# A change to a kernel

A Trainium2 kernel in raw Bass. Each change is traced through the code before it is run; then its result is given, and at the end why.

## The inputs

From the reference program:

~~~python
D_MODEL = 1024
BATCH = 1
SEQ = 512
DEPTH = 1
LRU_WIDTH = 512
LRU_BLOCKS = 8
LRU_BD = LRU_WIDTH // LRU_BLOCKS
LRU_C = 8.0
CONV_W = 4
DIFF_HEADS = 4
DIFF_HD = 64
DIFF_QBLK = 128
SWA_HEADS = 8
SWA_KV_HEADS = 2
SWA_GROUP = SWA_HEADS // SWA_KV_HEADS
SWA_HD = 64
WINDOW = 128
SWA_BLK = WINDOW
N_BRANCHES = 3
BRANCH_WIDTH = 512
REL_BUCKETS = 32
REL_MAX_DIST = 128
N_ATTN_HEADS = DIFF_HEADS + SWA_HEADS
N_EXPERTS = 32
TOP_K = 4
D_FF = 1024
SWIGLU_LIMIT = 7.0
SWIGLU_ALPHA = 1.702
MOE_BLK = 128
NORM_EPS = 1e-6
NEG_INF = -1e30
IN_SPLITS = (LRU_WIDTH, LRU_WIDTH,
             DIFF_HEADS * 2 * DIFF_HD, DIFF_HEADS * 2 * DIFF_HD, DIFF_HEADS * 2 * DIFF_HD,
             SWA_HEADS * SWA_HD, SWA_KV_HEADS * SWA_HD, SWA_KV_HEADS * SWA_HD,
             N_BRANCHES * D_MODEL)
IN_WIDTH = sum(IN_SPLITS)
DN_HEADS = 8
DN_HEAD_DIM = 64
DN_WIDTH = DN_HEADS * DN_HEAD_DIM
DN_CONV = 3
DN_CHUNK = 64
ATT_GROUPS = ((128, 1), (512, 4), (2048, 16))
N_GROUPS = 3
def setup_inputs(seed=0):
    out = dict(first_inputs(seed))
    for name, value in second_inputs(seed + 1).items():
        if name != "x":
            out[name + "_2"] = value
    return out
def setup_inputs(seed=0):
    import zlib
    import numpy as np
    out = dict(_drawn_inputs(seed))
    spreads = {}
    factors = {'norm_mix': 5.698,
     'norm_ffn': 2.866,
     'conv_b': 3.281,
     'lru_ba': 8.0,
     'lru_bx': 8.0,
     'diff_qnorm': 8.0,
     'diff_knorm': 8.0,
     'diff_lambda': 4.247,
     'diff_subln': 38.121,
     'swa_qnorm': 8.0,
     'swa_knorm': 8.0,
     'swa_sinks': 200.0,
     'b_router': 14.574,
     'b1': 8.0,
     'b2': 42.304,
     'dn_out_norm_w_2': 21.092,
     'attn_q_norm_w_2': 23.759,
     'attn_k_norm_w_2': 22.407,
     'norm2_w_2': 6.488}
    for name, (base, spread) in spreads.items():
        noise = np.random.default_rng([zlib.crc32(name.encode()), seed]).standard_normal(out[name].shape)
        drawn = base * np.exp(spread * noise) if base else spread * noise
        out[name] = jnp.asarray(drawn.astype(out[name].dtype))
    for name, factor in factors.items():
        out[name] = (out[name] * factor).astype(out[name].dtype)
    return out
~~~

## The kernel

This version passes the check below. Parts that the changes do not touch are left out, as marked.

~~~python
from contextlib import ExitStack, contextmanager
import math
import numpy as np
import concourse.bass as bass
from concourse import mybir
F32 = mybir.dt.float32
U32 = mybir.dt.uint32
I32 = mybir.dt.int32
F32R = mybir.dt.float32r
ACT = mybir.ActivationFunctionType
ALU = mybir.AluOpType
AX = mybir.AxisListType
P = 128
T = 512
TT = T // P
D = 1024
DK = D // P
# ... lines 18 to 22 left out
E = 32
TOPK = 4
DFF = 1024
# ... lines 26 to 118 left out
    for name, (_, n) in COLS.items():
# ... lines 120 to 129 left out
    at = -(-nc.sbuf_base // 32) * 32
    full = stack.enter_context(nc.sbuf_tensor(name, shape, F32))
    return full, nc.alloc_sbuf_tensor_at(name + "_part", shape, F32R, offset=at)
def product(nc, out, x, y, start, stop, gives=None):
    first = nc.tensor.matmul(out, x[0], y[0], start=start, stop=False)
# ... lines 135 to 138 left out
class WeightRing:
    def __init__(self, nc, ctx):
        self.nc = nc
        self.buf, self.part = twin(nc, ctx, "weight_ring", [P, 12, UNIT_F])
        self.loaded = [ctx.enter_context(nc.semaphore(f"weights_loaded{s}")) for s in range(8)]
# ... lines 144 to 176 left out
        for _ in range(n):
# ... lines 178 to 222 left out
def build(nc, a, out):
    ctx = ExitStack()
    with ctx:
        dma_ok = ctx.enter_context(nc.allow_non_contiguous_dma(reason="weight tiles are strided"))
        ring = WeightRing(nc, ctx)
        def sb(stack, name, shape, dt=F32):
            return stack.enter_context(nc.sbuf_tensor(name, shape, dt))
        x_tok, x_part = twin(nc, ctx, "x_tok", [P, TT, D])
        xn_tok, xn_part = twin(nc, ctx, "xn_tok", [P, TT, D])
        cols = sb(ctx, "cols", [P, NCOLS])
        const_w = sum(n for _, n in CONST_W)
        const = sb(ctx, "const", [P, const_w])
        small = sb(ctx, "small", [P, 64])
        ps = ctx.enter_context(nc.psum_tensor("ps", [P, 8, 512], F32))
        K = {}
        at = 0
# ... lines 239 to 241 left out
        ident, head_sum, ones = K["ident"], K["head_sum"], K["ones"]
# ... lines 243 to 246 left out
        def stage(*names):
            with ExitStack() as s:
                sems = [s.enter_context(nc.semaphore(n)) for n in names]
                with nc.Block() as block:
                    yield [block] + sems
                nums = [x.num for x in sems]
                nc.all_engine_barrier(sems_to_clear=range(min(nums), max(nums) + 1))
# ... lines 254 to 258 left out
        ring.slots = 4
# ... lines 260 to 267 left out
        ring.add_pair(wide(w_in, 2560), DK, 512, by_rows=False)
# ... lines 269 to 310 left out
        gate_rows = sb(first_block, "gate_rows", [P, 2, D])
        def reset_ring():
            nums = [s.num for s in ring.loaded + [ring.used, ring.rounded, ring.split]]
            nc.all_engine_barrier(sems_to_clear=range(min(nums), max(nums) + 1))
# ... lines 315 to 327 left out
            def _(sp):
                sp.dma_start(c_raw, a["columns"][:, 0:DK]).then_inc(c_loaded, 16)
                for c in range(DK):
                    sp.dma_start(ring.buf[:, 4 + c, :], w_ada[P * c:P * c + P, 0:2048]).then_inc(tile_loaded[c], 16)
                    if c == 1:
                        sp.dma_start(cols[:, :], a["columns"]).then_inc(small_loaded, 16)
                for t in range(TT):
                    sp.dma_start(x_tok[:, t, :], a["x"][0, P * t:P * t + P, :]).then_inc(x_loaded[t], 16)
                sp.wait_ge(c_loaded, 16)
                sp.wait_ge(cond_ready, 1)
                ring.load(sp, 2)
# ... lines 339 to 357 left out
            def _(pe):
                pe.wait_ge(const_loaded, 16)
                for b in range(16):
                    pe.wait_ge(mod_summed, b // 8 + 1)
                    last = nc.tensor.matmul(ps[:, 0, b:b + 1], mod_sum[:, P * b:P * b + P], ones[:, 0:1], start=True, stop=True)
                last.then_inc(picked, 1)
# ... lines 364 to 410 left out
        NORM = ["norm_summed", "norm_rooted", "norm_rows", "norm_turned", "norm_full", "norm_odd", "norm_hi", "norm_lo"]
# ... lines 412 to 464 left out
        xn_flat = xn_tok[:, :, :].rearrange("p t d -> p (t d)")
        def chan(buf, at_, n=BC, w=T):
# ... lines 467 to 927 left out
        def stream(hT, elements, batches, units, order, sq, factors, v_turn, stats, s_buf, p_turned, sub=None, merge=None, side=None, lse_of=None, mods=None):
# ... lines 929 to 950 left out
            with stage("group_ready", "bank_free0", "bank_free1", "squared", "summed", "rooted", "factors_ready", "spread_ready",
# ... lines 952 to 1155 left out
                def _(act):
# ... lines 1157 to 1269 left out
                    def round_weights():
                        act.wait_ge(weights_ready, 1)
                        nc.scalar.activation(lse_of["parts"][0:8], lse_of["turned"], ACT.Copy).then_inc(shares_rounded, 1)
# ... lines 1273 to 1312 left out
                def _(dve):
# ... lines 1314 to 1444 left out
                    def split_weights():
                        dve.wait_ge(shares_rounded, 1)
                        nc.vector.tensor_tensor(lse_of["parts"][32:40], lse_of["turned"], lse_of["parts"][0:8], ALU.subtract).then_inc(shares_split, 1)
# ... lines 1448 to 1503 left out
        def merge_elements(elements, sources, gates_first=()):
            unit = max([e["unit"] for e in elements], default=-1) + 1
            first = []
# ... lines 1507 to 1578 left out
        order = lay_out(elements, batches, units, subs=[4 * h + 3 for h in range(4)], room_after=("weigh", 15), out_after=("evict", 15),
                        gate_after=("scale", 2, 1), mods=8, after=[[("evict", 15)], [("sub_mul", 3), ("score", 23)], [("read", 23)]])
# ... lines 1581 to 1596 left out
                def _(sp):
                    ring.load(sp, 6 * NB)
# ... lines 1599 to 1667 left out
                def _(sp):
                    if load_x is not None:
                        sp.dma_start(x_tok[:, :, :], load_x.rearrange("(t p) d -> p t d", p=P)).then_inc(x_loaded, 16)
                    for dst, src in more:
                        sp.dma_start(dst, src).then_inc(more_loaded, 16)
                    ring.load(sp, 4)
                    if more:
                        sp.wait_ge(more_loaded, 16 * len(more))
# ... lines 1676 to 1694 left out
                def _(act):
                    for k in range(DK):
                        nc.scalar.activation(hi[:, k, :], full[:, k, :], ACT.Copy).then_inc(rounded, 1)
                    for j in range(2):
                        ring.ahead("act", act, first_unit + 2 * j + 2)
                        for t in range(TT):
                            act.wait_ge(x_ready, 4 * j + t + 1)
                            nc.scalar.activation(ring.buf[:, 11 - 4 * j, 512 * t:512 * t + 512], x_tok[:, t, 512 * j:512 * j + 512], ACT.Square,
                                                 accum_out=small[:, 4 * j + t:4 * j + t + 1])
# ... lines 1704 to 1735 left out
        slot_hot = sb(moe, "slot_hot", [P, TOPK * TT, P])
# ... lines 1737 to 1777 stand in the diff
                    sp.wait_ge(h_ready, t + 1)
# ... lines 1779 to 1790 stand in the diff
                    if k >= 4:
# ... lines 1792 to 1795 left out
                def turn_back(t):
                    if t >= 2:
                        pe.wait_ge(h_ready, t - 1)
# ... lines 1799 to 1817 left out
                pe.wait_ge(chosen_ready, 1)
                nc.tensor.matmul(ps[:, 1, 0:E * TT + E], K["before"], chosen[:, :, :].rearrange("p t e -> p (t e)"), start=True, stop=False)
                nc.tensor.matmul(ps[:, 1, 0:E * TT + E], ones, chosen_before[:, :, :].rearrange("p t e -> p (t e)"), start=False, stop=True)\
                    .then_inc(places_ready, 1)
                pe.wait_ge(rows_made, 2 * TOPK)
                for j in range(TOPK * TT):
                    pe.wait_ge(slots_ready, j + 1)
# ... lines 1825 to 1836 stand in the diff
                norm_root(act, True)
                round_first(0)
                round_first(1)
                for k in range(0, DK, 2):
                    act.wait_ge(norm_turned, k + 1)
                    nc.scalar.activation(hfT[:, k, :], ps[:, k % 4, :], ACT.Identity, scale=mod_cols[:, 32 + k:33 + k],
                                         bias=mod_cols[:, 24 + k:25 + k]).then_inc(hf_even, 1)
                    if k in (2, 4):
                        round_first(1 + k // 2)
                act.wait_ge(turned_logits, 1)
                nc.scalar.activation(logits_t[:, :], ps[0:E, 4, :], ACT.Copy).then_inc(logits_copied, 1)
                for t in range(TT):
                    act.wait_ge(h_turned, t + 1)
                    nc.scalar.activation(h_out[:, t, :], h_banks(t), ACT.Copy).then_inc(h_ready, 1)
                act.wait_ge(hot_made, 1)
                for j in range(TOPK):
# ... lines 1853 to 1862 stand in the diff
                nc.vector.scalar_tensor_tensor(mod_cols[:, 32:40], mod_cols[:, 32:40], 1.0, col("norm_ffn", 0, 8), ALU.add, ALU.mult)
# ... lines 1864 to 1919 left out
                for j in range(TOPK * TT):
                    nc.vector.tensor_scalar(slot_hot[:, j, :], K["slot_iota"], slot_of[:, j // TT, j % TT:j % TT + 1], None, ALU.is_equal)\
                        .then_inc(slots_ready, 1)
                nc.vector.tensor_copy(most[:, :], small[:, 12:13])
                for j in range(TOPK):
                    nc.vector.tensor_tensor(placed[:, j], hot[:, j], logits[:, :, :], ALU.mult)
                dve.drain()
# ... lines 1927 to 1934 stand in the diff
                nc.vector.reciprocal(small[:, 4:4 + TT], small[:, 0:TT])
                dve.drain()
                nc.vector.tensor_tensor(soft[:, :, :], soft[:, :, :], small[:, 4:4 + TT].unsqueeze(2).to_broadcast([P, TT, TOPK]), ALU.mult)
                dve.drain()
                for j in range(TOPK):
                    nc.vector.tensor_tensor(placed[:, j], hot[:, j], soft[:, :, j:j + 1].to_broadcast([P, TT, E]), ALU.mult)
# ... lines 1941 to 1963 stand in the diff
            class Turn:
                def __init__(self, r, k, e, s):
                    self.first, self.last = s == 0, s == 12 * E - 4
# ... lines 1967 to 2005 left out
            def meet(eng, count):
                eng.drain()
                eng.nop().then_inc(joined, 1)
                eng.wait_ge(joined, count)
# ... lines 2010 to 2015 left out
# ... lines 2016 to 2022 stand in the diff
                def load_b1(e):
                    row = b1[e:e + 1, :] if isinstance(e, int) else b1[bass.ds(e, 1), :]
                    for r in range(2):
                        sp.dma_start(b1_full[r:P:32, :], row.rearrange("e (n f) -> (e n) f", n=4)).then_inc(b1_loaded, 16)
# ... lines 2027 to 2058 left out
                    each_turn(sp, prologue, turn)
# ... lines 2060 to 2070 stand in the diff
                def one_round(r):
                    if rounds:
                        pool.wait_ge(table_read, r + 1)
# ... lines 2074 to 2094 left out
            def on_tensor(pe):
# ... lines 2096 to 2100 left out
                def up(t):
# ... lines 2102 to 2107 left out
                    for k in range(DK):
                        h = t.half(k)
                        w_hi, w_lo = hi_half(h), lo_half(h)
                        x_hi, x_lo = xg_hi[:, k, :], xg_lo[:, k, :]
                        pe.wait_ge(w_split, h[0] + 1)
                        for n in range(4):
# ... lines 2114 to 2119 stand in the diff
                        pe.wait_ge(b2_added, 4)
                    for m in range(4):
# ... lines 2122 to 2125 left out
                        for k in range(2):
                            x_hi, x_lo = (x[:, 2 * m + k, :] for x in (hid_hi, hid_lo))
                            for n in range(2):
                                f = slice(512 * n, 512 * n + 512)
                                last = product(nc, ps[:, 6 + n, :], (x_hi, x_lo), (w_hi[:, k, f], w_lo[:, k, f]),
# ... lines 2131 to 2141 stand in the diff
                        if j == 0:
                            pe.wait_ge(hot_ready, t.block)
                        last = nc.tensor.matmul(ps[:, 5, 0:2 * E], slot_hot[:, j, :], hot_row[:, j // TT, j % TT].rearrange("p a e -> p (a e)"),
# ... lines 2145 to 2163 stand in the diff
                        turn_inputs(1 - t.parity, t.nth_after)
                    if not t.first:
# ... lines 2166 to 2177 left out
            def on_scalar(act):
# ... lines 2179 to 2191 left out
                def read_out(t):
                    buf = 1 - t.parity
                    act.wait_ge(y_free, t.i)
                    act.wait_ge(used, t.half(3 if t.last else 11)[0] + (1 + free0))
                    nc.scalar.activation(y_out[:, buf, :], ps[:, 6:8, :].rearrange("p b n -> p (b n)"), ACT.Copy).then_inc(y_read, 1)
                def prologue(t):
                    round_b1(t.i)
                    if rounds:
                        for o in range(4):
                            round_half(t, o)
# ... lines 2202 to 2207 stand in the diff
                            act.wait_ge(turned, t.i * 2 + (s - 1))
                            nc.scalar.activation(hid_hi[:, 4 * s:4 * s + 4, :],
                                                 ps[:, 4 + s, :].rearrange("p (c n) -> p c n", c=4), ACT.Copy).then_inc(hid_rounded, 1)
                    if not t.last:
# ... lines 2212 to 2215 left out
                        for s in range(2):
                            act.wait_ge(glu_ready, t.i * 2 + (s + 1))
                            half = slice(512 * s, 512 * s + 512)
                            nc.scalar.activation(glu[:, half], glu[:, half], ACT.Gelu_apprx_sigmoid).then_inc(act_ready, 1)
                        if t.more:
                            round_inputs(t.i + 2)
                        if not t.first:
                            for o in range(12, 16):
                                round_half(t, o)
# ... lines 2225 to 2235 stand in the diff
                    dve.wait_ge(w_rounded, h[0] + 1)
                    nc.vector.tensor_tensor(lo_half(h), full_half(h), hi_half(h), ALU.subtract).then_inc(w_split, 1)
                def split_b1(n):
                    dve.wait_ge(b1_rounded, n + 2)
                    nc.vector.scalar_tensor_tensor(b1_parts[:, :], b1_full[:, :], K["b1_low"], b1_parts[:, :], ALU.mult, ALU.subtract)\
                        .then_inc(b1_ready, 1)
                def split_inputs(n):
                    for s in range(2):
                        dve.wait_ge(xg_rounded, n * 2 + (s - 1))
                        last = nc.vector.tensor_tensor(xg_lo[:, 4 * s:4 * s + 4, :], ps[:, 4 + s, :].rearrange("p (c n) -> p c n", c=4),
                                                       xg_hi[:, 4 * s:4 * s + 4, :], ALU.subtract)
# ... lines 2247 to 2253 stand in the diff
                        nc.vector.tensor_scalar(slot_of[:, :, :], slot_of[:, :, :], -float(P), None, ALU.add)
                        dve.drain()
                        for j in range(TOPK * TT):
                            nc.vector.tensor_scalar(slot_hot[:, j, :], K["slot_iota"], slot_of[:, j // TT, j % TT:j % TT + 1], None, ALU.is_equal)
                        dve.drain().then_inc(hot_ready, 1)
                        dve.wait_ge(table_ready, t.block)
                        dve.wait_ge(y_free, t.i + 2)
# ... lines 2261 to 2268 stand in the diff
                        for o in range(4):
                            split_half(t, o)
                    else:
# ... lines 2272 to 2278 stand in the diff
                            dve.wait_ge(hid_rounded, t.i * 2 + (s - 1))
                            nc.vector.tensor_tensor(hid_lo[:, 4 * s:4 * s + 4, :],
                                                    ps[:, 4 + s, :].rearrange("p (c n) -> p c n", c=4),
                                                    hid_hi[:, 4 * s:4 * s + 4, :], ALU.subtract).then_inc(hid_ready, 1)
# ... lines 2283 to 2288 stand in the diff
                        for s in range(2):
                            pairs = ps[:, 2 * s:2 * s + 2, :].rearrange("p b (n two) -> p b n two", two=2)
                            half = slice(512 * s, 512 * s + 512)
                            nc.vector.tensor_scalar(glu[:, half].rearrange("p (b n) -> p b n", b=2), pairs[:, :, :, 0], LIMIT, None,
                                                    ALU.min).then_inc(glu_ready, 1)
# ... lines 2294 to 2301 stand in the diff
                            half = slice(512 * s, 512 * s + 512)
                            dve.wait_ge(act_ready, t.i * 2 + (s + 1))
                            nc.vector.scalar_tensor_tensor(lin[:, half], lin[:, half], 1.0, glu[:, half], ALU.add, ALU.mult)\
# ... lines 2305 to 2310 left out
                with when_needed(dve):
# ... lines 2312 to 2319 stand in the diff
        pass_sems = ["hot_ready", "table_ready", "table_read", "x_turned", "xg_rounded", "xg_ready", "up_read",
# ... lines 2321 to 2336 stand in the diff
                sp.wait_ge(y_stored[0], 16 * (E // 2 - 1))
                sp.wait_ge(y_stored[1], 16 * (E // 2 - 2))
                sp.dma_start(y_of[0], rows_of(0)).then_inc(first_rows, 16)
                sp.wait_ge(halves_used, 12 * E - 4)
                sp.wait_ge(y_stored[1], 16 * (E // 2 - 1))
                sp.dma_start(y_of[1], rows_of(1)).then_inc(second_rows, 16)
# ... lines 2343 to 2346 left out
                for t in range(TT):
                    sp.dma_start(y_of[3][:, t, :], rows_of(3)[:, t, :]).then_inc(last_rows[t], 16)
                sp.wait_ge(second_added, 1)
                for u, (tile, dims) in enumerate(first_tiles):
                    sp.dma_start(ring.view(ring.buf, u, dims), tile).then_inc(tiles_loaded, 16)
# ... lines 2352 to 2365 stand in the diff
                    act.wait_ge(x_ready, t + 1)
# ... lines 2367 to 2372 stand in the diff
                dve.wait_ge(first_rows, 16)
# ... lines 2374 to 2402 left out
        ring.limit = None
# ... lines 2404 to 2451 left out
            def _(sp):
                for _ in range(2):
                    ring.landed_before(sp)
                sp.dma_start(x_mid.rearrange("(t p) d -> p t d", p=P), x_tok[:, :, :]).then_inc(x_stored, 16)
                sp.dma_start(w_ab, w_in2[:, 2048:2080].rearrange("(k p) n -> p k n", p=P)).then_inc(ab_loaded, 16)
                sp.dma_start(masks[:, :, :], a["joins"].rearrange("p (m i) -> p m i", i=HD)).then_inc(ab_loaded, 16)
                ring.load(sp, 8)
                sp.wait_ge(ab_loaded, 32)
                sp.wait_ge(x_stored, 16)
# ... lines 2461 to 2661 left out
        joined, kbg = room[8:10], room[10:12]
# ... lines 2663 to 2976 left out
            def _(sp):
                ring.load(sp, 2)
            @block.tensor
            def _(pe):
                for n, t in enumerate(tiles_in_order):
                    pe.wait_ge(rows_ready, n + 1)
                    for c in range(BC):
                        last = nc.tensor.transpose(ps[:, 4 + n, P * c:P * c + P], v_tok[:, t, P * c:P * c + P], ident)
                    last.then_inc(turned, 1)
            @block.scalar
            def _(act):
                for pair in tile_pairs:
                    nc.scalar.activation(v_tok[:, pair, :], dn_out[:, pair, :], ACT.Square).then_inc(squared, 1)
                act.wait_ge(sums_ready, 1)
                nc.scalar.activation(roots, sums, ACT.Sqrt, scale=1.0 / HD, bias=col("eps")).then_inc(rooted, 1)
                ring.ahead("act", act, first_unit)
                for n, t in enumerate(tiles_in_order):
                    act.wait_ge(turned, n + 1)
                    act.wait_ge(rows_ready, TT)
                    nc.scalar.activation(dn_out[:, :, P * t:P * t + P], ps[:, 4 + n, :].rearrange("p (c n) -> p c n", c=BC), ACT.Copy)
# ... lines 2997 to 3081 left out
        order = lay_out(elements, batches, units, out_after=("evict", 23), after=[[], [("w_sum",)]], lse=True)
# ... lines 3083 to 3100 left out
            def _(sp):
                ring.load(sp, FFC)
# ... lines 3103 to 3180 left out
            def _(pe):
                for j in range(ND):
                    w = ring.take(pe)
                    pe.wait_ge(hid_split, j + 1)
                    for t in range(TT):
                        for h in range(2):
                            for k in range(2):
                                tok = slice(P * t, P * t + P)
                                last = product(nc, ps[:, 2 * t + h, :], (hid_hi2[:, j % 4, k, tok], actT_lo[:, 2 * j + k, tok]),
                                               cols_of(w, k, 512 * h, 512), j == 0 and k == 0, j == ND - 1 and k == 1)
                        if j == ND - 1:
                            last.then_inc(down_ready, 1)
                    if j < ND - 1:
                        last.then_inc(ring.used, 1)
            @block.scalar
            def _(act):
                for j in range(ND):
                    if j >= 4:
                        act.wait_ge(ring.used, first_down - ring.base + j - 3)
                    nc.scalar.activation(hid_hi2[:, j % 4], actT[:, 2 * j:2 * j + 2, :], ACT.Copy).then_inc(hid_rounded, 1)
                    ring.ahead("act", act, first_down + j + 1)
            @block.vector
            def _(dve):
                for j in range(ND):
                    dve.wait_ge(hid_rounded, j + 1)
                    nc.vector.tensor_tensor(actT_lo[:, 2 * j:2 * j + 2, :], actT[:, 2 * j:2 * j + 2, :], hid_hi2[:, j % 4], ALU.subtract)\
                        .then_inc(hid_split, 1)
                    ring.ahead("dve", dve, first_down + j + 1)
                for t in range(TT):
                    dve.wait_ge(down_ready, t + 1)
                    nc.vector.tensor_tensor(x_tok[:, t, :], x_tok[:, t, :], ps[:, 2 * t:2 * t + 2, :].rearrange("p b n -> p (b n)"),
                                            ALU.add).then_inc(rows_ready, 1)
            @block.sync
            def _(sp):
                ring.load(sp, ND)
                for t in range(TT):
                    sp.wait_ge(rows_ready, t + 1)
                    sp.dma_start(out[0, P * t:P * t + P, :], x_tok[:, t, :]).then_inc(stored, 16)
                sp.wait_ge(stored, 16 * TT)
# ... lines 3220 to 3230 left out
    order = [0, 1, 2, 3] + [4 + 4 * g + j for g in range(2) for j in SWA_ORDER]
# ... lines 3232 to 3253 left out
~~~

## The check

Each version is built for the chip and then run in the instruction-level simulator with its race detector on. The run must end, and the outputs must be finite and agree with the reference within bounds. A version can fail by a data race, a semaphore race, a deadlock, NaN or inf, wrong values, a read of memory that it has not written, or a refusal by the build. The simulator fills memory that was never written with NaN and refuses most reads of bytes that still belong to an earlier tile.

## Change 1, to the kernel above

~~~diff
--- before.py
+++ after.py
@@ -1737,41 +1737,49 @@
         h_rows = nc.dram_tensor("h_rows", (T, D), F32).ap()
         x_rows = sb(moe, "gathered_rows", [P, 2, D])
         y_rows = nc.dram_tensor("y_rows", (TOPK * T, D), F32).ap()
-        router = ctx.enter_context(ExitStack())
-        hfT = sb(router, "hfT", [P, DK, T])
-        logits_t = sb(router, "logits_turned", [E, T])
-        logits = sb(router, "logits", [P, TT, E])
-        w_router = sb(router, "w_router_rows", [P, DK, E])
-        b2_sb = sb(router, "b2_rows", [E, D])
-        chosen = sb(router, "chosen", [P, TT + 1, E])
-        chosen_before = sb(router, "chosen_before", [P, TT + 1, E])
-        weight_te = sb(router, "weight_te", [P, TT, E])
-        hot = sb(router, "hot", [P, TOPK, TT, E])
-        placed = sb(router, "placed", [P, TOPK, TT, E])
-        top = sb(router, "top", [P, TT, 8])
-        top_at = sb(router, "top_at", [P, TT, 8], U32)
-        top_atf = sb(router, "top_atf", [P, TT, 8])
-        pairs_at = sb(router, "pairs_at", [P, TT, 4])
-        weight_et, bias_rows2 = xn_flat[0:E, 0:T], xn_flat[0:E, T:T + D]
+        experts = ctx.enter_context(ExitStack())
+        xg_hi = sb(experts, "gathered_hi", [P, DK, P], F32R)
+        xg_lo = sb(experts, "gathered_lo", [P, DK, P], F32R)
+        b1_pick = sb(experts, "b1_pick", [P, 1], F32R)
+        b1_full = sb(experts, "b1_full", [P, 512])
+        b1_parts = sb(experts, "b1_parts", [P, 512], F32R)
+        glu = sb(experts, "glu", [P, DFF])
+        lin = sb(experts, "lin", [P, DFF])
+        hid_hi = sb(experts, "hidden_hi", [P, DK, P], F32R)
+        hid_lo = sb(experts, "hidden_lo", [P, DK, P], F32R)
+        y_out = sb(experts, "expert_out", [P, 2, D])
+        top_at = sb(experts, "top_at", [P, TT, 8], U32)
+        hfT = ring.buf[:, 4:6, :].rearrange("p s n -> p (s n)").rearrange("p (k t) -> p k t", k=DK)
+        y_flat = y_out[:, :, :].rearrange("p a d -> p (a d)")
+        by_tile = lambda at, n, w: y_flat[:, at:at + n * w].rearrange("p (t e) -> p t e", t=n)
+        by_choice = lambda at: y_flat[:, at:at + TOPK * TT * E].rearrange("p (j t e) -> p j t e", j=TOPK, t=TT)
+        logits, weight_te = by_tile(0, TT, E), by_tile(128, TT, E)
+        chosen, chosen_before = by_tile(256, TT + 1, E), by_tile(416, TT + 1, E)
+        hot, placed = by_choice(576), by_choice(1088)
+        top, top_atf, pairs_at = by_tile(1600, TT, 8), by_tile(1632, TT, 8), by_tile(1664, TT, 4)
+        logits_t = lin[0:E, 0:T]
+        w_router = lin[:, T:T + DK * E].rearrange("p (k e) -> p k e", k=DK)
+        b2_sb = glu[0:E, :]
+        xn_part_flat = xn_part[:, :, :].rearrange("p t d -> p (t d)")
+        w_parts, b2_parts = xn_part_flat[0:3 * E, 0:T], xn_part_flat[0:3 * E, T:T + D]
+        bias_rows2 = xn_flat[0:E, T + D:T + 2 * D]
         iota_e = K["slot_iota"][:, 0:E].unsqueeze(1).to_broadcast([P, TT, E])
-        def read_tables(nc, dve):
+        def read_tables(nc, dve, made=None):
             nc.vector.tensor_scalar(spare[:, :], ps[:, 5, E:2 * E], float(TOPK * T), None, ALU.add)
             dve.drain()
             nc.vector.scalar_tensor_tensor(x_at[:, :], spare[:, :], float(1 - TOPK), ps[:, 5, 0:E], ALU.add, ALU.max)
+            if made is not None:
+                dve.drain().then_inc(made, 1)
             nc.vector.scalar_tensor_tensor(y_at[:, :], ps[:, 5, 0:E], float(TOPK), spare[:, :], ALU.mult, ALU.add)
-        with stage(*NORM, "tables_loaded", "first_rounded", "hf_even", "hf_odd", "h_turned", "h_ready", "h_stored", "turned_logits", "logits_copied",
-                   "logits_ready", "hot_made", "rows_made", "tops_ready", "exps_ready", "chosen_ready", "places_ready", "slots_ready", "table_ready",
-                   "weights_ready", "weights_turned") as (
-                block, *norm_sems, tables_loaded, first_rounded, hf_even, hf_odd, h_turned, h_ready, h_stored, turned_logits, logits_copied,
-                logits_ready, hot_made, rows_made, tops_ready, exps_ready, chosen_ready, places_ready, slots_ready, table_ready,
-                weights_ready, weights_turned):
+        def route(norm_sems, tables_loaded, first_rounded, hf_even, hf_odd, h_turned, h_ready, h_stored, turned_logits, logits_copied,
+                  logits_ready, hot_made, rows_made, tops_ready, exps_ready, chosen_ready, places_ready, slots_ready, table_ready,
+                  weights_ready, weights_turned, tables_made, rows_cleared, bias_made, parts_rounded, parts_ready):
             norm_turned = norm_sems[3]
             norm_root, norm_factors, norm_rows, _, _, _ = norm_steps(norm_sems, (0, 1, 2, 3), None, None, None, None, None)
             norm_ready = norm_sems[2]
             hf = lambda k: (hf_odd if k % 2 else hf_even, k // 2 + 1)
             h_banks = lambda t: ps[:, 2 + 4 * (t % 2):4 + 4 * (t % 2), :].rearrange("p b n -> p (b n)")
-            @block.sync
-            def _(sp):
+            def on_sync(sp):
                 sp.dma_start(w_router[:, :, :], a["w_router"][0].rearrange("(k p) e -> p k e", p=P)).then_inc(tables_loaded, 16)
                 sp.dma_start(b2_sb[:, :], a["b2"][0]).then_inc(tables_loaded, 16)
                 for t in range(TT):
@@ -1779,12 +1787,10 @@
                     sp.dma_start(h_rows[P * t:P * t + P, :], h_out[:, t, :]).then_inc(h_stored, 16)
                 ring.settle(sp)
                 sp.wait_ge(h_stored, 16 * TT)
-            @block.gpsimd
-            def _(pool):
+            def on_gpsimd(pool):
                 nc.gpsimd.memset(x_rows[:, :, :], 0.0)
-                pool.drain()
-            @block.tensor
-            def _(pe):
+                pool.drain().then_inc(rows_cleared, 1)
+            def on_tensor(pe):
                 def turn(k):
                     if k == 0:
                         pe.wait_ge(norm_ready, TT)
@@ -1825,12 +1831,12 @@
                     last = nc.tensor.matmul(ps[:, 5, 0:2 * E], slot_hot[:, j, :], hot_row[:, j // TT, j % TT].rearrange("p a e -> p (a e)"),
                                             start=(j == 0), stop=(j == TOPK * TT - 1))
                 last.then_inc(table_ready, 1)
+            def turn_weights(pe):
                 pe.wait_ge(weights_ready, 1)
                 for t in range(TT):
-                    last = nc.tensor.transpose(ps[0:E, 4, P * t:P * t + P], weight_te[:, t, :], ident)
+                    last = nc.tensor.transpose(ps[0:E, 6, P * t:P * t + P], weight_te[:, t, :], ident)
                 last.then_inc(weights_turned, 1)
-            @block.scalar
-            def _(act):
+            def on_scalar(act):
                 def round_first(o):
                     act.wait_ge(ring.loaded[ring.slot(moe_at + o)], ring.landed(moe_at + o))
                     nc.scalar.activation(ring.part[:, 8 + o, :], ring.buf[:, o, :], ACT.Copy).then_inc(first_rounded, 1)
@@ -1853,10 +1859,19 @@
                     nc.scalar.activation(hot_row[:, j, :, 1, :], hot[:, j], ACT.Copy, scale=float(j - TOPK * T)).then_inc(rows_made, 1)
                 act.wait_ge(tops_ready, 1)
                 nc.scalar.activation(soft[:, :, :], soft[:, :, :], ACT.Exp).then_inc(exps_ready, 1)
+                act.wait_ge(bias_made, 1)
+                for r in range(2):
+                    nc.scalar.activation(b2_parts[E * r:E * r + E, :], bias_rows2, ACT.Copy).then_inc(parts_rounded, 1)
+            def round_weights(act):
                 act.wait_ge(weights_turned, 1)
-                nc.scalar.activation(weight_et, ps[0:E, 4, :], ACT.Copy)
-            @block.vector
-            def _(dve):
+                for r in (0, 2):
+                    nc.scalar.activation(w_parts[E * r:E * r + E, :], ps[0:E, 6, :], ACT.Copy).then_inc(parts_rounded, 1)
+            def split_weights(dve):
+                dve.wait_ge(parts_rounded, 4)
+                nc.vector.tensor_tensor(w_parts[E:2 * E, :], ps[0:E, 6, :], w_parts[0:E, :], ALU.subtract)
+                nc.vector.tensor_tensor(b2_parts[2 * E:3 * E, :], bias_rows2, b2_parts[0:E, :], ALU.subtract)
+                dve.drain().then_inc(parts_ready, 1)
+            def on_vector(dve):
                 def split_first(o):
                     dve.wait_ge(first_rounded, o + 1)
                     nc.vector.tensor_tensor(ring.part[:, o, :], ring.buf[:, o, :], ring.part[:, 8 + o, :], ALU.subtract)
@@ -1927,8 +1942,10 @@
                 nc.vector.tensor_reduce(soft[:, :, :].rearrange("p t j -> p j t"), placed[:, :, :, :], AX.X, ALU.add)
                 dve.drain()
                 nc.vector.tensor_tensor(soft[:, :, :], soft[:, :, :], top[:, :, 0:1].to_broadcast([P, TT, TOPK]), ALU.subtract).then_inc(tops_ready, 1)
+                nc.vector.tensor_tensor(bias_rows2, b2_sb, gate_rows[0:E, 1, :], ALU.mult).then_inc(bias_made, 1)
                 dve.wait_ge(table_ready, 1)
-                read_tables(nc, dve)
+                read_tables(nc, dve, tables_made)
+                dve.drain().then_inc(tables_made, 1)
                 dve.wait_ge(exps_ready, 1)
                 nc.vector.tensor_reduce(small[:, 0:TT], soft[:, :, :], AX.X, ALU.add)
                 dve.drain()
@@ -1941,23 +1958,11 @@
                 dve.drain()
                 nc.vector.tensor_reduce(weight_te[:, :, :].rearrange("p t e -> p (t e)"), placed[:, :, :, :].rearrange("p j t e -> p (t e) j"), AX.X, ALU.add)
                 dve.drain().then_inc(weights_ready, 1)
-                nc.vector.tensor_tensor(bias_rows2, b2_sb[:, :], gate_rows[0:E, 1, :], ALU.mult)
-        router.close()
-        experts = ctx.enter_context(ExitStack())
-        xg_hi = sb(experts, "gathered_hi", [P, DK, P], F32R)
-        xg_lo = sb(experts, "gathered_lo", [P, DK, P], F32R)
-        b1_pick = sb(experts, "b1_pick", [P, 1], F32R)
-        b1_full = sb(experts, "b1_full", [P, 512])
-        b1_parts = sb(experts, "b1_parts", [P, 512], F32R)
-        glu = sb(experts, "glu", [P, DFF])
-        lin = sb(experts, "lin", [P, DFF])
-        hid_hi = sb(experts, "hidden_hi", [P, DK, P], F32R)
-        hid_lo = sb(experts, "hidden_lo", [P, DK, P], F32R)
-        y_out = sb(experts, "expert_out", [P, 2, D])
+            return (on_sync, on_gpsimd, on_tensor, on_scalar, on_vector), (turn_weights, round_weights, split_weights)
         LIMIT = 7.0
         gathered = [ctx.enter_context(nc.semaphore(f"gathered{n}")) for n in range(2)]
         y_stored = [ctx.enter_context(nc.semaphore(f"y_stored{n}")) for n in range(2)]
-        def experts_pass(rounds, prefetched, sems, joined):
+        def experts_pass(rounds, prefetched, sems, joined, routed=None):
             free0 = 0 if prefetched else 8
             HALVES = 12 * E
             slot0 = moe_at % 4 // 2 if prefetched else 0
@@ -2016,7 +2021,9 @@
             (hot_ready, table_ready, table_read, x_turned, xg_rounded, xg_ready, up_read,
              glu_ready, act_ready, hidden_ready, turned, hid_rounded, hid_ready, y_read, y_free,
              b1_loaded, b1_rounded, b1_ready, w_rounded, w_split, b2_summed, b2_added, used, *loaded) = sems
-            b2_banks = lambda t: ps[:, (0, 2, 6, 6)[t]:(0, 2, 6, 6)[t] + 2, :]
+            b2_banks = ps[:, 6:8, :]
+            if not rounds:
+                tables_made, rows_cleared, h_ready, parts_ready, (turn_weights, round_weights, split_weights) = routed
             b1 = a["b1"][0]
             before = 16 * (E // 2) if rounds else 0
             def on_sync(sp):
@@ -2060,11 +2067,16 @@
             def on_gpsimd(pool):
                 def gather(r, e):
                     pool.wait_ge(x_turned, r * E + e + 1)
+                    if e == 0 and not rounds:
+                        pool.wait_ge(rows_cleared, 1)
+                        pool.wait_ge(tables_made, 1)
                     nc.gpsimd.indirect_dma_start(x_rows[:, e % 2, :], None, h_rows,
                                                  bass.IndirectOffsetOnAxis(x_at[:, e:e + 1], 0), bounds_check=T - 1, oob_is_err=False)\
                         .then_inc(gathered[e % 2], 16)
                 def scatter(r, e):
                     pool.wait_ge(y_read, r * E + e + 2)
+                    if e == 0 and not rounds:
+                        pool.wait_ge(tables_made, 2)
                     nc.gpsimd.indirect_dma_start(y_rows, bass.IndirectOffsetOnAxis(y_at[:, e:e + 1], 0), y_out[:, e % 2, :], None,
                                                  bounds_check=TOPK * T - 1, oob_is_err=False)\
                         .then_inc(y_stored[e % 2], 16)
@@ -2114,6 +2126,8 @@
                             f = slice(512 * n, 512 * n + 512)
                             last = product(nc, ps[:, n, :], (x_hi, x_lo), (w_hi[:, f], w_lo[:, f]), False, k == DK - 1)
                         last.then_inc(used, 1)
+                        if t.first and not rounds and k % 2 == 0:
+                            output_bias(k // 2)
                 def down(t):
                     pe.wait_ge(y_read, t.i)
                     if not rounds:
@@ -2131,11 +2145,10 @@
                                                m == 0 and k == 0, m == 3 and k == 1)
                         last.then_inc(used, 1)
                 def output_bias(t_):
-                    if t_ == 3:
-                        pe.wait_ge(b2_added, 3)
+                    pe.wait_ge(*((b2_added, t_) if t_ else (parts_ready, 1)))
                     for j in range(2):
-                        last = nc.tensor.matmul(b2_banks(t_)[:, j, :], weight_et[:, P * t_:P * t_ + P],
-                                                bias_rows2[:, 512 * j:512 * j + 512], start=True, stop=True)
+                        last = nc.tensor.matmul(b2_banks[:, j, :], w_parts[:, P * t_:P * t_ + P],
+                                                b2_parts[:, 512 * j:512 * j + 512], start=True, stop=True)
                     last.then_inc(b2_summed, 1)
                 def prologue(t):
                     for j in range(TOPK * TT if rounds else 0):
@@ -2145,19 +2158,16 @@
                                                 start=(j == 0), stop=(j == TOPK * TT - 1))
                     if rounds:
                         last.then_inc(table_ready, 1)
+                        pe.wait_ge(table_read, t.block)
                     else:
-                        output_bias(0)
-                        output_bias(1)
-                    if rounds:
-                        pe.wait_ge(table_read, t.block)
+                        pe.wait_ge(tables_made, 2)
+                        pe.wait_ge(h_ready, TT)
                     turn_inputs(0, t.nth)
                     if not rounds:
-                        output_bias(2)
+                        turn_weights(pe)
                 def turn(t):
                     if not t.last:
                         up(t)
-                    if t.first and not rounds:
-                        output_bias(3)
                     if not t.first:
                         pe.wait_ge(hid_ready, t.i * 2)
                     if t.more:
@@ -2202,6 +2212,8 @@
                     else:
                         act.nop().then_inc(w_rounded, 4)
                     round_inputs(t.i + 1)
+                    if not rounds:
+                        round_weights(act)
                 def turn(t):
                     if not t.first:
                         for s in range(2):
@@ -2225,11 +2237,14 @@
                     if not t.first:
                         read_out(t)
                 with when_needed(act):
-                    nc.scalar.activation(b1_full[:, :], const[:, 0:512], ACT.Copy, scale=0.0).then_inc(b1_rounded, 1)
-                    nc.scalar.activation(b1_pick[:, :], K["b1_pick"], ACT.Copy)
-                    act.drain()
-                    act.nop().then_inc(y_read, 1)
+                    if rounds:
+                        clear_bias(act)
                     each_turn(act, prologue, turn)
+            def clear_bias(act):
+                nc.scalar.activation(b1_full[:, :], const[:, 0:512], ACT.Copy, scale=0.0).then_inc(b1_rounded, 1)
+                nc.scalar.activation(b1_pick[:, :], K["b1_pick"], ACT.Copy)
+                act.drain()
+                act.nop().then_inc(y_read, 1)
             def on_vector(dve):
                 def split_half(t, o):
                     h = t.half(o)
@@ -2247,7 +2262,7 @@
                     last.then_inc(xg_ready, 1)
                 def add_bias(t_):
                     dve.wait_ge(b2_summed, t_ + 1)
-                    nc.vector.tensor_tensor(x_tok[:, t_, :], x_tok[:, t_, :], b2_banks(t_).rearrange("p b n -> p (b n)"), ALU.add)\
+                    nc.vector.tensor_tensor(x_tok[:, t_, :], x_tok[:, t_, :], b2_banks.rearrange("p b n -> p (b n)"), ALU.add)\
                         .then_inc(b2_added, 1)
                 def prologue(t):
                     if rounds:
@@ -2261,8 +2276,6 @@
                         read_tables(nc, dve)
                         dve.drain().then_inc(table_read, 1)
                     if not rounds:
-                        add_bias(0)
-                        add_bias(1)
                         dve.drain().then_inc(up_read, 1)
                     split_b1(t.i)
                     if rounds:
@@ -2272,7 +2285,7 @@
                         nc.vector.engine_nop().then_inc(w_split, 4)
                     split_inputs(t.i + 1)
                     if not rounds:
-                        add_bias(2)
+                        split_weights(dve)
                 def turn(t):
                     if not t.first:
                         for s in range(2):
@@ -2283,6 +2296,8 @@
                     if not t.last:
                         for o in range(4, 11):
                             split_half(t, o)
+                            if t.first and not rounds and o in (5, 7, 8, 10):
+                                add_bias((5, 7, 8, 10).index(o))
                         if t.more:
                             split_b1(t.i + 1)
                         dve.wait_ge(used, t.half(7)[0] + (1 + free0))
@@ -2294,8 +2309,6 @@
                             last = nc.vector.tensor_scalar(lin[:, half].rearrange("p (b n) -> p b n", b=2), pairs[:, :, :, 1], -LIMIT, LIMIT,
                                                            ALU.max, ALU.min)
                         last.then_inc(up_read, 1)
-                        if t.first and not rounds:
-                            add_bias(3)
                         split_half(t, 11)
                         dve.drain()
                         for s in range(2):
@@ -2312,8 +2325,7 @@
                     if rounds:
                         nc.vector.engine_nop().then_inc(up_read, 1)
                     each_turn(dve, prologue, turn)
-            return on_sync, on_gpsimd, on_tensor, on_scalar, on_vector
-        reset_ring()
+            return on_sync, on_gpsimd, on_tensor, on_scalar, on_vector, clear_bias
         rooms = lambda n: ring.buf[:, n:n + 2, :].rearrange("p s n -> p (s n)").rearrange("p (t d) -> p t d", t=TT)
         y_of = [xn_tok[:, :, :], rooms(0), rooms(2), rooms(8)]
         junk = rooms(10)
@@ -2321,16 +2333,24 @@
                      "glu_ready", "act_ready", "hidden_ready", "turned", "hid_rounded", "hid_ready", "y_read", "y_free",
                      "b1_loaded", "b1_rounded", "b1_ready", "w_rounded", "w_split", "b2_summed", "b2_added", "halves_used"]
         first_tiles = ring.units[block2_at:block2_at + 2]
-        with stage(*pass_sems, *[f"late_{n}" for n in pass_sems], *[f"late_tiles_loaded{n}" for n in range(8)], "joined",
-                   "first_rows", "second_rows", "third_rows", *[f"last_rows{t}" for t in range(TT)], "second_added", "x_ready", "tiles_loaded") as (
+        route_sems = ["tables_loaded", "first_rounded", "hf_even", "hf_odd", "h_turned", "h_ready", "h_stored", "turned_logits", "logits_copied",
+                      "logits_ready", "hot_made", "rows_made", "tops_ready", "exps_ready", "chosen_ready", "places_ready", "slots_ready", "table_made",
+                      "weights_ready", "weights_turned", "tables_made", "rows_cleared", "bias_made", "parts_rounded", "parts_ready"]
+        with stage(*pass_sems, *[f"tiles_loaded{n}" for n in range(8)], *[f"late_{n}" for n in pass_sems], *[f"late_tiles_loaded{n}" for n in range(8)],
+                   *NORM, *route_sems, "joined", "first_rows", "second_rows", "third_rows", *[f"last_rows{t}" for t in range(TT)], "second_added", "x_ready", "tiles_loaded") as (
                 block, *sems):
             n = len(pass_sems)
-            joined, first_rows, second_rows, third_rows, *last_rows, second_added, x_ready, tiles_loaded = sems[2 * n + 8:]
-            of_pass = experts_pass(0, True, sems[0:n] + ring.loaded[0:8], joined)
-            of_rounds = experts_pass(T // P - 1, False, sems[n:2 * n + 8], joined)
+            of_route = 2 * n + 16 + len(NORM)
+            routing = sems[of_route:of_route + len(route_sems)]
+            joined, first_rows, second_rows, third_rows, *last_rows, second_added, x_ready, tiles_loaded = sems[of_route + len(route_sems):]
+            of_router, in_pass = route(sems[2 * n + 16:of_route], *routing)
+            tables_made, rows_cleared, h_ready, parts_ready = routing[20], routing[21], routing[5], routing[24]
+            of_pass = experts_pass(0, True, sems[0:n + 8], joined, (tables_made, rows_cleared, h_ready, parts_ready, in_pass))
+            of_rounds = experts_pass(T // P - 1, False, sems[n + 8:2 * n + 16], joined)
             halves_used = sems[n - 1]
             @block.sync
             def _(sp):
+                of_router[0](sp)
                 of_pass[0](sp)
                 of_rounds[0](sp)
                 rows_of = lambda j: y_rows[:, :].rearrange("(t p j) d -> j p t d", p=P, j=TOPK)[j]
@@ -2352,14 +2372,18 @@
                 sp.wait_ge(tiles_loaded, 32)
             @block.gpsimd
             def _(pool):
+                of_router[1](pool)
                 of_pass[1](pool)
                 of_rounds[1](pool)
             @block.tensor
             def _(pe):
+                of_router[2](pe)
                 of_pass[2](pe)
                 of_rounds[2](pe)
             @block.scalar
             def _(act):
+                of_pass[5](act)
+                of_router[3](act)
                 of_pass[3](act)
                 of_rounds[3](act)
                 for t in range(TT):
@@ -2367,6 +2391,7 @@
                     nc.scalar.activation(junk[:, t, :], x_tok[:, t, :], ACT.Square, accum_out=small[:, 8 + t:9 + t])
             @block.vector
             def _(dve):
+                of_router[4](dve)
                 of_pass[4](dve)
                 of_rounds[4](dve)
                 total, gate = y_of[0], gate_rows[:, 1, :]
~~~

### Trace

1. The hunks, in the diff's order.
 - Allocation: the `router` stack is gone. `experts` buffers are allocated earlier. hfT moves to `ring.buf[:, 4:6]`. The small tables move into `y_out`, `logits_t` and `w_router` into `lin`, and `b2_sb` into `glu`. `w_parts` and `b2_parts` are 96-row F32R views of `xn_part`; `bias_rows2` takes xn_flat columns 1536:2560.
 - `read_tables` gains an increment of `made` after `x_at`.
 - The routing stage becomes `route`, a set of functions without its own block. `rows_cleared`, `bias_made`, `parts_rounded`, `parts_ready` and `tables_made` are new.
 - Weight transposes move to bank 6 and are split out for the expert pass.
 - `experts_pass` takes `routed`. `gather` waits on `rows_cleared` and `tables_made` 1, `scatter` on `tables_made` 2.
 - `output_bias` uses only banks 6:8, called after k = 0, 2, 4, 6; `add_bias` follows halves 5, 7, 8, 10.
 - `clear_bias` runs before the scalar router. `reset_ring()` is removed, and the pass gets eight semaphores of its own.
 - One stage now holds router, pass and rounds.

2. Do the overlaid tables fit? logits 0:128, weight_te 128:256, chosen 256:416 (5*32), chosen_before 416:576, hot 576:1088, placed 1088:1600, top 1600:1632, top_atf 1632:1664, pairs_at 1664:1680. `y_flat` has 2048 columns. In `lin`, `logits_t` takes 0:512 and `w_router` 512:768 of 1024. hfT needs 8*512 = 4096 columns, and the UNIT_F lines are not printed. Only `top_at` (128 bytes per partition) is added to the experts' footprint, so space needs no sum.

3. Are the semaphore slices aligned? `pass_sems` has 23 names, so n = 23. The order is 23, 8, 23, 8, NORM 8, then 25 route names. `sems[0:n+8]`, `sems[n+8:2*n+16]` and `of_route = 2*n+16+8` match. In `route_sems`, index 5 is h_ready, 20 tables_made, 21 rows_cleared, 24 parts_ready. The stage makes 106; with the handful of ring and gathered semaphores printed this is below the 256 on the core, of which some are reserved.

4. Is the bias product right? Rows 0:32 of `w_parts` are high, 32:64 low, 64:96 high; `b2_parts` has high, high, low. The sum is hi·hi + lo·hi + hi·lo. `parts_rounded` receives 2 from `on_scalar` and 2 from `round_weights`, meeting `dve.wait_ge(parts_rounded, 4)`. The two DVE subtractions have at most one PSUM input, and the SBUF pair starts in quadrant 0. All operands are legal.

5. Can bank 6 collide? `h_banks(1)` and `h_banks(3)` are banks 6:8, read by ScalarE. PE runs `pe.wait_ge(h_ready, TT)` before `turn_weights`, so those reads are over. ScalarE reads bank 6 after `weights_turned`, VectorE after `parts_rounded` 4, and PE writes it again only after `parts_ready`. Bank 5 is released by `pe.wait_ge(tables_made, 2)`: the second increment is on a drain after `y_at`. The PSUM handoffs hold.

6. Does the bias interleave deadlock? After k = 0 PE needs parts_ready, from the DVE prologue, whose ScalarE input depends on the PE prologue. After k = 2 it needs b2_added 1, given after half 5; after k = 4, b2_added 2, after half 7; after k = 6, b2_added 3, after half 8. DVE needs b2_summed 1 to 4 at halves 5, 7, 8, 10, and PE gives them at k = 0, 2, 4, 6. If half o needs about o-3 units used, half 10 needs 7, and k = 6 has already incremented `used` to 7. The exact ring condition is in left-out lines. No cycle appears in the printed ones.

7. Do the expert pass's writes overtake the router's reads? VectorE itself reads `b2_sb` and later writes `glu`, with `dve.drain()` calls between. `lin` is read by PE for the logits, which precede everything DVE derives from them. `y_out` is written by `read_out` only after `round_weights` waited for `weights_turned`, hence after PE read `weight_te`. SP begins the pass after `sp.wait_ge(h_stored, 16 * TT)`, and each store follows the transposes of hfT. New tile loads therefore cannot cross hfT.

8. What replaces the old stage barrier for `h_rows`? It is DRAM, written by `sp.dma_start(h_rows[P * t:P * t + P, :], h_out[:, t, :]).then_inc(h_stored, 16)` and read by the indirect gather on the pool queue. Formerly SP waited 16*4 = 64 on `h_stored`, and the stage's end put an all-engine barrier before any gather. Now the pool runs `of_router[1](pool)`, a memset and a drain, then goes straight into `of_pass[1]`.

9. Which waits stand before gather 0? `x_turned` 1, `rows_cleared` 1, `tables_made` 1. `rows_cleared` is the pool's own memset. `tables_made` comes from VectorE after `table_ready`, from PE after `rows_made` and `slots_ready`. ScalarE's `rows_made` does follow its `h_ready` increments, but those mean `h_out` is filled in SBUF; they start the stores and do not report them finished.

10. Could `x_turned` carry the order? Its threshold is 1 for the first gather and 2 for the second, before PE's `turn_inputs`, so early increments come from left-out lines. `routed` holds tables_made, rows_cleared, h_ready, parts_ready and the functions: h_stored (routing index 6) is not passed into `experts_pass`, so no line of the pass can wait on it by that name. The only printed waiter is SP. PE's `h_ready` wait does not help either.

11. Does DMA order help? The stores go out on SP's queue, the gather on the pool's. The Trainium skill's DMA page says nothing orders DMAs across the 16 engines, that one engine's order does not make an earlier write visible, and that a dependent DMA must have its issuer wait on the first one's completion semaphore. That wait is missing here. Real timing may favour the stores, since the table work takes a while, but no edge exists. A left-out `dve.wait_ge(h_stored, ...)` before `tables_made` would alter this; none is printed.

12. The remainder. The ring's later reset after removing `reset_ring()` is in left-out lines. `clear_bias` touches `b1_full` and `b1_pick`, which the router does not use. `h_out`'s place is not printed, so its overlap with `bias_rows2` cannot be judged.

13. Weighing. PSUM, slices, counts and the bias schedule close. The gather's read of `h_rows` against SP's four stores lost its only visible ordering with the barrier. The forecast is a data race on `h_rows`, found at the first gather, with some doubt left for unseen waits on VectorE.

Verdict before the run: it fails with a data race (chance of passing: 30 in 100).

### Result

The version failed with a data race.

~~~text
RaceCondition: Single-core race (core 0)
READ(h_rows) without proper synchronization with prior op WRITE(h_rows) that updates h_stored to 16, but this READ only waited on h_stored >= 0 since its last clear or decrement (4 increments before that are not counted). Both are SDMA packets (numbered per (queue, engine) ring, over the whole run, in the order their producers registered them): prior is packets on HWDGE queue of SP (qSPDynamicHW) engines 0,1,2,3,4,5,6,7,8,9,10,11,12,13,14,15 (#65 on engine 0); current is packet #72 on SWDGE queue 0 (qPoolDynamic) engine 0: different DMA queues, and nothing but a waited semaphore orders packets [cut]
Prior Instruction I-4939 :  SP DMACopy wait:S[h_ready]>=1 out=[dt.float32@h_rows_set:[[1024, 128], [1, 1024]]] in=[dt.float32@weight_ring_set+12288:[[24576, 128], [1, 1024]]] queue=qSPDynamicHW mode=Copy oob_is_err=True cce_op=AluOpType.bypass single_packet=False ant_dge_precooked=True  update:S[h_stored]+=16
Current Instruction I-5607 :  PL DMACopy out=[dt.float32@gathered_rows_set:[[2048, 128], [1, 1024]]] in=[dt.float32@h_rows_set:[[1024, 512], [1, 1024]], dt.uint32@token_of_slot_set:[[32, 128], [1, 1]], R[Pool_val_511_5605]] queue=qPoolDynamic mode=Copy oob_is_err=False cce_op=AluOpType.bypass single_packet=False ant_dge_precooked=False  update:S[gathered0]+=16
~~~

## Trying a fix

Steps 8 to 11 found it: I-4939 is an SP store updating `h_stored`, I-5607 gather 0 reading `h_rows` with `h_stored >= 0`. The removed stage barrier had ordered them. Pool must await all four stores, 64, before gather 0; its program order covers later gathers.

~~~diff
--- before.py
+++ after.py
@@ -2024,5 +2024,5 @@
             b2_banks = ps[:, 6:8, :]
             if not rounds:
-                tables_made, rows_cleared, h_ready, parts_ready, (turn_weights, round_weights, split_weights) = routed
+                tables_made, rows_cleared, h_ready, h_stored, parts_ready, (turn_weights, round_weights, split_weights) = routed
             b1 = a["b1"][0]
             before = 16 * (E // 2) if rounds else 0
@@ -2070,4 +2070,5 @@
                     if e == 0 and not rounds:
                         pool.wait_ge(rows_cleared, 1)
+                        pool.wait_ge(h_stored, 16 * TT)
                         pool.wait_ge(tables_made, 1)
                     nc.gpsimd.indirect_dma_start(x_rows[:, e % 2, :], None, h_rows,
@@ -2345,6 +2346,6 @@
             joined, first_rows, second_rows, third_rows, *last_rows, second_added, x_ready, tiles_loaded = sems[of_route + len(route_sems):]
             of_router, in_pass = route(sems[2 * n + 16:of_route], *routing)
-            tables_made, rows_cleared, h_ready, parts_ready = routing[20], routing[21], routing[5], routing[24]
-            of_pass = experts_pass(0, True, sems[0:n + 8], joined, (tables_made, rows_cleared, h_ready, parts_ready, in_pass))
+            tables_made, rows_cleared, h_ready, h_stored, parts_ready = routing[20], routing[21], routing[5], routing[6], routing[24]
+            of_pass = experts_pass(0, True, sems[0:n + 8], joined, (tables_made, rows_cleared, h_ready, h_stored, parts_ready, in_pass))
             of_rounds = experts_pass(T // P - 1, False, sems[n + 8:2 * n + 16], joined)
             halves_used = sems[n - 1]
~~~

Four stores of 16 give exactly 64, so the pool's wait covers every row before gather 0 on all queues. No store needs a gather, so the wait closes no cycle, and no semaphore or space is added. `routing[6]` is `h_stored`, and both tuples grow alike. The remaining risk is another order that the old barrier supplied, hidden in left-out lines; the printed handoffs of `y_out`, `glu`, `lin` and bank 6 look closed. Chance of passing: 80 in 100.

The patched version passed the check.

The pass confirms that `pool.wait_ge(h_stored, 16 * TT)` cures the fault, though the patched version was not run on a chip. Only the first pass's gather 0 waits, so nothing is over-ordered: the one overlap given up is a gather that reads `h_rows` while stores are in flight. The merged stage, the overlays and the bias schedule stay.

## Why change 1 failed

Before the change, SP's wait for the full count on `h_stored` and then the stage's closing `nc.all_engine_barrier` protected the gather. On trn2 too the gather could read rows of `h_rows` before the stores have landed. The deciding rule, stated in the Trainium skill's "DMA: Bandwidth & Descriptors", is that nothing orders DMAs across the engines, so the dependent DMA's issuer must wait on the first one's completion semaphore.

The trace in hindsight. The forecast was right, and steps 8 to 11 decided it; they hold. The recount agrees: 25 route names, 106 semaphores in the stage, 64 for four stores.

Steps 6, 10 and 12 rested in part on left-out lines. The message settles step 11's doubt about an unseen VectorE wait on `h_stored`. It also places `h_out` in the weight ring, away from `bias_rows2`, which closes step 12's question. The patched version leaves the bias interleave of step 6 as it was and does not restore `reset_ring()`, so both survive the simulator's check.

To carry over. When two stages are merged and a barrier between them goes, list each buffer that one DMA writes and a later DMA reads, even where one engine issues both, and require the reader's issuing engine to be ordered after the store's completion, as here by a wait, directly or through a chain, on its full completion count, not on the semaphore that started it.
